# A change to a kernel

A Trainium2 kernel in raw Bass. Each change is traced through the code before it is run; then its result is given, and at the end why.

## The inputs

From the reference program:

~~~python
D_MODEL = 1024
BATCH = 1
SEQ = 512
DEPTH = 1
D_MIX = D_MODEL
A_HEADS = 8
A_HEAD_DIM = 64
A_WIDTH = A_HEADS * A_HEAD_DIM
IDX_HEADS = 8
IDX_DIM = 32
TOPK_MAX = 256
B_HEADS = 8
B_NOPE_DIM = 64
B_ROPE_DIM = 32
B_V_DIM = 64
B_WIDTH = B_HEADS * B_V_DIM
Q_LORA = 256
KV_LORA = 128
ROPE_THETA = 10000.0
Q_BLOCK = 128
DEEPNORM_ALPHA = (2 * DEPTH) ** 0.25
DEEPNORM_BETA = (8 * DEPTH) ** -0.25
LN_EPS = 1e-5
RMS_EPS = 1e-6
IN_SPLITS = (A_WIDTH, A_WIDTH, A_WIDTH, A_WIDTH, IDX_HEADS * IDX_DIM, IDX_DIM, IDX_HEADS,
             Q_LORA, KV_LORA, B_ROPE_DIM, B_WIDTH)
D_IN = sum(IN_SPLITS)
kernel_name = "hymba_dsa_mla_deepnorm_layer"
_drawn_inputs = setup_inputs
def setup_inputs(seed: int = 0) -> dict:
    key = jax.random.key(seed)
    ks = jax.random.split(key, 10)
    x = jax.random.normal(ks[0], (BATCH, SEQ, D_MODEL), jnp.float32)
    positions = jnp.broadcast_to(jnp.arange(SEQ, dtype=jnp.int32), (BATCH, SEQ))
    col_scale = jnp.concatenate([
        jnp.ones((2 * A_WIDTH,), jnp.float32),
        jnp.full((A_WIDTH,), DEEPNORM_BETA, jnp.float32),
        jnp.ones((D_IN - 3 * A_WIDTH,), jnp.float32)])
    w_in = jax.random.normal(ks[1], (DEPTH, D_MODEL, D_IN), jnp.float32) * (D_MODEL ** -0.5) * col_scale
    q_norm_g = 1.0 + 0.01 * jax.random.normal(ks[2], (DEPTH, Q_LORA), jnp.float32)
    w_uq = jax.random.normal(ks[3], (DEPTH, Q_LORA, B_HEADS * (B_NOPE_DIM + B_ROPE_DIM)), jnp.float32) * (Q_LORA ** -0.5)
    kv_norm_g = 1.0 + 0.01 * jax.random.normal(ks[4], (DEPTH, KV_LORA), jnp.float32)
    ukv_scale = jnp.concatenate([jnp.ones((B_NOPE_DIM,), jnp.float32),
                                 jnp.full((B_V_DIM,), DEEPNORM_BETA, jnp.float32)])
    w_ukv = (jax.random.normal(ks[5], (DEPTH, KV_LORA, B_HEADS, B_NOPE_DIM + B_V_DIM), jnp.float32)
             * (KV_LORA ** -0.5) * ukv_scale).reshape(DEPTH, KV_LORA, B_HEADS * (B_NOPE_DIM + B_V_DIM))
    w_out = jax.random.normal(ks[6], (DEPTH, D_MIX, D_MODEL), jnp.float32) * (D_MIX ** -0.5) * DEEPNORM_BETA
    ln_g = 1.0 + 0.01 * jax.random.normal(ks[7], (DEPTH, D_MODEL), jnp.float32)
    ln_b = 0.01 * jax.random.normal(ks[8], (DEPTH, D_MODEL), jnp.float32)
    return {"x": x, "positions": positions, "w_in": w_in, "q_norm_g": q_norm_g,
            "w_uq": w_uq, "kv_norm_g": kv_norm_g, "w_ukv": w_ukv, "w_out": w_out,
            "ln_g": ln_g, "ln_b": ln_b}
def setup_inputs(seed=0):
    import zlib
    import numpy as np
    out = dict(_drawn_inputs(seed))
    spreads = {}
    factors = {'q_norm_g': 8.0, 'w_uq': 3.33, 'kv_norm_g': 8.0, 'ln_g': 5.73, 'ln_b': 5.982}
    for name, (base, spread) in spreads.items():
        noise = np.random.default_rng([zlib.crc32(name.encode()), seed]).standard_normal(out[name].shape)
        drawn = base * np.exp(spread * noise) if base else spread * noise
        out[name] = __import__('jax').numpy.asarray(drawn.astype(out[name].dtype))
    for name, factor in factors.items():
        out[name] = (out[name] * factor).astype(out[name].dtype)
    return out
~~~

## The kernel

This version passes the check below. Parts that the changes do not touch are left out, as marked.

~~~python
import numpy as np
import concourse.bass as bass
from concourse import mybir
from contextlib import ExitStack
P = 128
SEQ, D_MODEL = 512, 1024
TT = SEQ // P
KT = D_MODEL // P
A_HEADS, A_DIM = 8, 64
A_WIDTH = A_HEADS * A_DIM
IDX_HEADS, IDX_DIM = 8, 32
TOP_K = min(256, SEQ // 4)
# ... lines 13 to 16 left out
ALPHA = 2 ** 0.25
LN_EPS, RMS_EPS = 1e-5, 1e-6
BANK = 512
FREQ_A, FREQ_B = A_DIM // 2, ROPE_D // 2
NEG = -3.0e38
TAKEN = -3.3e38
def build(nc, x, xT, positions, pos_row, freqs, w_in, q_norm_g, w_uq, kv_norm_g, w_ukv, w_out, ln_g, ln_b, out):
# ... lines 24 to 27 left out
    N_LAT = Q_LORA + KV_LORA + ROPE_D
# ... lines 29 to 31 left out
    G_IDX, G_LAT, G_Q, G_K, G_V, G_GA, G_GB = range(7)
# ... lines 33 to 44 left out
    LOADS = [None if q in SPLIT_LOADS else w_cols(*FRONT[2 * q], FRONT[2 * q][1] + 2) for q in range(KT)]
    LOADS += [w_cols(g, 2 * q, 2 * q + 2) for g in range(G_Q, NG) for q in range(KT // 2)]
    C_UQN = 2 * len(LOADS)
# ... lines 48 to 50 left out
    C_UKN = 2 * len(LOADS)
# ... lines 52 to 54 left out
    LOADS += [(w_out_v[:, k], BANK) for k in range(KT)]
    RING = 8
# ... lines 57 to 59 left out
    def loaded(c):
        q = c // 2
        return 16 * sum(2 if r in SPLIT_LOADS and r >= 2 else 1 for r in range(q % RPAIR, q + 1, RPAIR))
# ... lines 63 to 69 stand in the diff
    NPASS = 2 * TT
    BLOCKS = [(0, 3), (1, 2)]
    A_RANK = [v for block in BLOCKS for v in block]
    BLOCK_UNITS = 2 * HEADS
    TURN_RANK = [0, 1, 2, 3]
    def unit(u):
        if u < NU_A:
            n, r = divmod(u, BLOCK_UNITS)
            v, h = BLOCKS[n][r % 2], r // 2
        else:
            v, h = divmod(u, HEADS)
        m = ORDER[v % TT]
        return v, m, h, (m + 1) * P
    def turned_at(u):
        return [w for w, mine in ((u - A_T_LAG, range(NU_A)), (u - T_LAG, range(NU_A, NU))) if w in mine]
    def place_of(u):
        n, r = divmod(u, BLOCK_UNITS)
        start = PLACES[n][r % 2][r // 2 % 5]
        return start, start + unit(u)[3] * 4 / 1024
    def last_user(u):
# ... lines 90 to 96 stand in the diff
    G_AFTER = [turned_at(TURN_AT[i])[-1] for i in range(TT)]
    slots = []
    for u in range(NU):
        if not by_blocks(u):
            slots.append(u)
# ... lines 102 to 109 stand in the diff
    base = -(-nc.sbuf_base // 64) * 64
    def sb(name, kib, shape, dt=f32):
        return nc.alloc_sbuf_tensor_at(name, shape, dt, offset=base + int(kib * 1024))
# ... lines 113 to 116 left out
    w_hi = sb("w_hi", 32, [P, RING, BANK], f32r)
    w_lo = sb("w_lo", 48, [P, RING, BANK], f32r)
    wo_hi = sb("wo_hi", 32, [P, KT, 2, BANK], f32r)
# ... lines 120 to 128 stand in the diff
    ik_lo = sb("ik_lo", 88, [P, SEQ], f32r)
    latT_hi = sb("latT_hi", 80, [P, QL_T + 1, SEQ], f32r)
    latT_lo = sb("latT_lo", 86, [P, QL_T + 1, SEQ], f32r)
    oT0 = sb("oT0", 80, [P, 2, KT, P], f32r)
    wo_early = sb("wo_early", 80, [P, 2, 2, BANK])
    tmp = sb("tmp", 94, [P, 2, BANK])
    qpe_blk = sb("qpe_blk", 94, [P, B_HEADS, TT, ROPE_D])
    y = sb("y", 94, [P, D_MODEL])
# ... lines 137 to 151 left out
    kbT = sb("kbT", 114, [B_QK, B_HEADS, SEQ])
    kb_hi = sb("kb_hi", 154, [B_QK, B_HEADS, 2 * P], f32r)
# ... lines 154 to 162 stand in the diff
    lat_tok = sb("lat_tok", 143, [P, TT, N_LAT])
    gate = sb("gate", 138, [P, TT, D_MODEL])
    warm = sb("warm", 154, [P, P])
# ... lines 166 to 173 stand in the diff
    probsT = [sb(f"probsT{u}", place_of(u)[0], [P, unit(u)[3]]) for u in range(NU_A)]
    causal = sb("causal", 194, [P, SEQ])
    score = sb("score", 196, [P, (2 + 3 + 4) * P])
# ... lines 177 to 183 stand in the diff
    def wo_lo(k, half):
        return wo_lo_a[:, (C_OUT + 2 * k + half) % RING] if k < KT // 2 else wo_lo_b[:, k - KT // 2, half]
# ... lines 186 to 201 left out
    with ExitStack() as ctx:
        ps = ctx.enter_context(nc.psum_tensor("ps", [P, 8, BANK], f32))
        acc, side = ps[:, 0:4], ps[:, 4:8]
        ps_o, ps_y, ps_s, ps_pT = ps[:, 0:2], ps[:, 2:4], ps[:, 4:6], ps[:, 6:8]
        def sem(name):
            return ctx.enter_context(nc.semaphore(name))
# ... lines 208 to 210 left out
        pos_loaded, norm_g_loaded, ln_loaded = sem("pos_loaded"), sem("norm_g_loaded"), sem("ln_loaded")
        early_loaded = [sem(f"early_loaded{i}") for i in range(2)]
        raw_b_loaded = [sem(f"raw_b_loaded{i}") for i in range(KT // 2)]
        xres_loaded = [sem(f"xres_loaded{i}") for i in range(2)]
# ... lines 215 to 226 left out
        acc_read = [sem(f"acc_read{i}") for i in range(4)]
# ... lines 228 to 240 left out
        q_hi_ready, k_hi_ready = sem("q_hi_ready"), sem("k_hi_ready")
        bias_ready = sem("bias_ready")
# ... lines 243 to 250 stand in the diff
        ob_ps_read = sem("ob_ps_read")
        o_ps_read, gate_a_scaled, gate_a_turned = sem("o_ps_read"), sem("gate_a_scaled"), sem("gate_a_turned")
        rinv_a_ready = sem("rinv_a_ready")
        oT_hi_ready, oT_lo_ready = sem("oT_hi_ready"), sem("oT_lo_ready")
        out_ps_ready, out_ps_read, y_ready = sem("out_ps_ready"), sem("out_ps_read"), sem("y_ready")
# ... lines 256 to 261 left out
        F_LOGIT = F_IK + 1
        LOGITS = [(m, (h,)) for m in (2, 3) for h in range(IDX_HEADS)] + [(1, (h, h + 4)) for h in range(4)]
        LOGITS_USED = [sum(len(heads) for m, heads in LOGITS[:i + 1]) for i in range(len(LOGITS))]
        F_LAT = F_LOGIT + len(LOGITS)
# ... lines 266 to 270 left out
        A_END = A_VB + TT
# ... lines 272 to 277 left out
        ACC_LAST = [last_seen(range(A_END), b) - (2 if b == 0 else 0) for b in range(4)]
        SIDE_LAST = [last_seen(range(F_END), b) for b in range(4)]
        def wait_chunk_used(eng, c):
            g, k = divmod(c, KT)
            if c < N_MIXED - 1:
                eng.wait_ge(chunk_used, c + 1)
            elif c == N_MIXED - 1:
                eng.wait_ge(acc_ready, TT)
            elif c < 2 * KT - 1:
                eng.wait_ge(chunk_used, c)
            elif c == 2 * KT - 1:
                eng.wait_ge(side_ready, TT)
            elif k < KT - 1:
                eng.wait_ge(chunk_used, (KT - 1) * g + k + 1)
            else:
                eng.wait_ge(acc_ready, TT * (ACC_GROUP[g] + 1))
# ... lines 294 to 298 left out
        def wait_tok(eng, g, m):
            if g == G_LAT:
                eng.wait_ge(side_read[m], 2)
            else:
                eng.wait_ge(acc_read[m], acc_seen(TT * ACC_GROUP[g] + m) + 2)
        def low_part(eng, src, dst, h):
# ... lines 305 to 311 stand in the diff
        def by_dve(u):
            return u < NU_A and u % 2 == 0
        def wait_copied(eng, u):
            n = sum(by_dve(w) for w in range(u + 1))
            if by_dve(u):
                eng.wait_ge(probsT_copied_dve, n)
            else:
                eng.wait_ge(probsT_copied, u + 1 - n - sum(by_blocks(w) for w in range(u + 1)))
        def copy_free(eng, u):
            if u < NU_A:
# ... lines 322 to 335 stand in the diff
                return gate[:, m, 0:A_WIDTH].rearrange("p (a b) -> p a b", a=4)
            return gate[:, :, A_WIDTH + m * P:A_WIDTH + (m + 1) * P]
        def oa_bank(v):
            return (ps_o, ps_y)[A_RANK.index(v) // 2][:, A_RANK.index(v) % 2]
        def oT_low(eng, i, b):
            dst = (oT0, oT1)[i % 2]
            n = SPLIT_ORDER.index((i, b))
            eng.wait_ge(oT_hi_ready, n + 1)
            if n > 0:
                eng.wait_ge(oT_lo_ready, n)
            eng.tensor_tensor(dst[:, 1, 4 * b:4 * b + 4, :], oT_src(i, b), dst[:, 0, 4 * b:4 * b + 4, :],
                              ALU.subtract).then_inc(oT_lo_ready, 1)
# ... lines 348 to 353 left out
        def _(sp):
            def load(q):
                if q >= RPAIR:
                    sp.wait_ge(w_lo_ready, 2 * (q - RPAIR) + 2)
                s = 2 * (q % RPAIR)
                if q in SPLIT_LOADS:
                    for c in (2 * q, 2 * q + 1):
                        g, k = FRONT[c]
                        src, n = w_cols(g, k, k + 1)
# ... lines 363 to 365 left out
                else:
                    src, n = LOADS[q]
# ... lines 368 to 402 left out
            sp.wait_ge(q_low_ready, A_HEADS)
            for a in range(P // SQ):
                place(a, kbT[NOPE:B_QK, 0:1, :], kpe_blk, kpe_placed)
            def load_early(k):
                if k >= KT // 2 + 2:
                    sp.wait_ge(wo_hi_ready, 2 * WO_ORDER.index(k - 2) + 2)
                sp.dma_start(wo_early[:, k % 2], w_out_v[:, k]).then_inc(early_loaded[k % 2], 16)
            for k in range(1, KT // 2):
                load(C_OUT // 2 + k)
            sp.wait_ge(acc_ready, A_VB)
            sp.wait_ge(kpe_placed, 16 * P // SQ)
            sp.dma_start(kbT[NOPE:B_QK, 1:B_HEADS, :],
                         kbT[NOPE:B_QK, 0:1, :].broadcast_to([ROPE_D, B_HEADS - 1, SEQ])).then_inc(kpe_copied, 16)
            load_early(KT // 2)
            sp.wait_ge(qpe_blocked, TT)
            load(C_OUT // 2)
            for a in range(P // SQ):
                place(a, qbT[NOPE:B_QK, :, :], qpe_blk[:, :, :, :].rearrange("p h m t -> p (h m) t"), qpe_placed)
            sp.wait_ge(acc_ready, A_END)
            for k in range(KT // 2 + 1, KT):
                load_early(k)
# ... lines 424 to 447 stand in the diff
            pool.memset(warm[:, :], 0.0).then_inc(warm_ready, 1)
# ... lines 449 to 467 left out
            def rotate_first_keys():
# ... lines 469 to 473 left out
                src, t1, t2 = (v.rearrange("p (a f) -> p a f", a=2)
# ... lines 475 to 516 left out
            for m in range(TT):
# ... lines 518 to 523 left out
                src, t1, t2 = (v.rearrange("p (h a f) -> p h a f", a=2, f=FREQ_B)
# ... lines 525 to 574 left out
            def root(i):
                pool.wait_ge(var_ready, i + 1)
                pool.tensor_tensor(rstd, aggr[:, 2:3], minus_half[:, 0:1], ALU.pow).then_inc(rstd_ready, 1)
            def split_queries():
                t = slice(ORDER[PARTS_OF % TT] * P, (ORDER[PARTS_OF % TT] + 1) * P)
                hi = qb_parts[:, :, SEQ - P:SEQ]
                pool.wait_ge(scores_ready, NU_A + HEADS)
# ... lines 582 to 588 left out
            def split_keys(h):
                keys = slice(0, 2 * P)
                pool.wait_ge(scores_ready, NU_A + HEADS + h + 1)
# ... lines 592 to 594 left out
            pool.wait_ge(pv_done, NU_A)
            split_queries()
            for h in range(HEADS // 2):
                split_keys(h)
# ... lines 599 to 607 stand in the diff
            pool.tensor_tensor(y_last[:, cols], y_last[:, cols], lnb[:, cols], ALU.add).then_inc(last_ready, 1)
        @block.scalar
        def _(act):
# ... lines 611 to 627 left out
            def evac_group(g):
# ... lines 629 to 635 left out
                if g == G_LAT:
                    for m in range(TT):
# ... lines 638 to 641 left out
                        src = side[:, m, front_cols(G_LAT, m).stop - front_cols(G_LAT, m).start - N_LAT:][:, 0:N_LAT]
# ... lines 643 to 658 left out
            def relu_unit(i):
                m, heads = LOGITS[i]
                n, N = F_LOGIT + i, len(heads) * (m + 1) * P
# ... lines 662 to 672 left out
            def high_parts(src, dst, i, done):
                for a in range(2):
                    rows = slice(A_DIM * a, A_DIM * (a + 1))
# ... lines 676 to 720 left out
            def exp_unit(u):
                N = unit(u)[3]
# ... lines 723 to 725 left out
            for first, dst in ((A_QN, qbT), (A_KN, kbT)):
                for p in range(4):
                    act.wait_ge(acc_ready, first + p + 1)
                    act.activation(dst[0:NOPE, 2 * p, :], acc[0:NOPE, p], ACT.Copy).then_inc(acc_read[p], 1)
# ... lines 730 to 732 left out
            def copy_vb(m):
                act.wait_ge(acc_ready, A_VB + m + 1)
                act.activation(vb[:, m, :], acc[:, m], ACT.Copy).then_inc(acc_read[m], 2)
            def copy_probsT(u):
                N = unit(u)[3]
                act.wait_ge(transposed, slot_of[u] + 1)
                dst = copy_free(act, u)
# ... lines 740 to 746 stand in the diff
                if i == 0 and b == 0:
                    act.wait_ge(wo_hi_ready, 2 * KT)
                if i >= 2 and b == 0:
                    act.wait_ge(out_ps_ready, 2 * (i - 1))
                if b == 0:
                    act.wait_ge(o_ps_read, TURN_RANK.index(i) + 1)
                else:
                    act.wait_ge(ob_ps_read, i + 1)
                act.activation((oT0, oT1)[i % 2][:, 0, 4 * b:4 * b + 4, :], oT_src(i, b), ACT.Copy).then_inc(oT_hi_ready, 1)
            def turn_gate(i):
                n = slot_of[i,]
                act.wait_ge(transposed, n + 1)
                act.activation(gate[:, ORDER[i], 0:A_WIDTH], ps_pT[:, n % 2], ACT.Copy).then_inc(gate_a_turned, 1)
            for u in range(NU + T_LAG):
# ... lines 761 to 768 left out
                for t in range(1, TT - 1):
                    if u == HIGH_AT[t]:
                        copy_oT_hi(t, 0)
                if 2 <= u < A_HALF_AT:
# ... lines 773 to 776 left out
                if u == HIGH_AT[0]:
                    copy_oT_hi(0, 0)
# ... lines 779 to 788 stand in the diff
            act.wait_ge(last_centred, 1)
            act.wait_ge(rstd_ready, TT)
            act.activation(y_last[:, cols], y_last[:, cols], ACT.Copy, scale=rstd).then_inc(last_scaled, 1)
            act.wait_ge(last_ready, 1)
            act.dma_start(out[ORDER[TT - 1] * P:(ORDER[TT - 1] + 1) * P, cols], y_last[:, cols]).then_inc(stored, 16)
        @block.vector
        def _(dve):
# ... lines 796 to 862 left out
            for m in range(TT):
                wait_tok(dve, G_LAT, m)
                for j, (a, b) in enumerate(((0, Q_LORA), (Q_LORA, Q_LORA + KV_LORA))):
                    src = lat_tok[:, m, a:b]
# ... lines 867 to 885 left out
            for i, (m, heads) in enumerate(LOGITS):
                N = (m + 1) * P
# ... lines 888 to 932 left out
            def mask_unit(u):
                v, m, h, N = unit(u)
                a = v < TT
                bias = spans[m - 1] if a and m > 0 else causal[:, SEQ - N:SEQ]
                scale = (A_DIM if a else B_QK) ** -0.5
                dve.wait_ge(scores_ready, u + 1)
# ... lines 939 to 945 stand in the diff
                                       scalar=3.0e38, op0=ALU.add, op1=ALU.min,
                                       accum_out=neg_max[:, u % 8:u % 8 + 1]).then_inc(masked_ready, 1)
            for first, dst in ((A_QN, qbT), (A_KN, kbT)):
                for p in range(4):
                    dve.wait_ge(acc_ready, first + p + 1)
                    V.tensor_copy(dst[0:NOPE, 2 * p + 1, :], acc[NOPE:P, p]).then_inc(acc_read[p], 1)
                if first == A_QN:
                    for u in range(2):
                        mask_unit(u)
            def copy_probsT(u):
                dve.wait_ge(transposed, slot_of[u] + 1)
                V.tensor_copy(copy_free(dve, u), ps_pT[:, slot_of[u] % 2, 0:unit(u)[3]]).then_inc(probsT_copied_dve, 1)
            def row_sums_a(n):
                dve.wait_ge(probs_ready, BLOCK_UNITS * (n + 1))
                if n > 0:
                    dve.wait_ge(gate_a_scaled, 2 * n)
                V.reciprocal(rinv_a, row_sum[:, BLOCK_UNITS * n:BLOCK_UNITS * (n + 1)]).then_inc(rinv_a_ready, 1)
            def gate_oaT(v):
                half = gate[:, ORDER[v], 0:A_WIDTH]
                dve.wait_ge(gate_a_turned, TURN_RANK.index(v) + 1)
                dve.wait_ge(pv_done, BLOCK_UNITS * (A_RANK.index(v) // 2 + 1))
                V.tensor_tensor(half, oa_bank(v), half, ALU.mult).then_inc(o_ps_read, 1)
            def normalise_b(u):
                N, c = unit(u)[3], sum_col(u)
                dve.wait_ge(probs_ready, u + 1)
                if by_blocks(u):
# ... lines 972 to 986 stand in the diff
                    for p in range(4):
                        wait_tok(dve, G_GB, p)
                dve.wait_ge(pv_done, NU_A + HEADS * (i + 1))
                V.tensor_tensor(oT_src(i, 1), ps_o[:, i % 2].rearrange("p (a b) -> p a b", a=4), oT_src(i, 1),
                                ALU.mult).then_inc(ob_ps_read, 1)
            def ln_residual(i, b):
                cols, v = PIECES[i][b], held(i, b)
                src = out_ps(i, b)
                if b == 0:
                    dve.wait_ge(xres_loaded[i % 2], 16 * (i // 2 + 1))
# ... lines 997 to 1003 stand in the diff
                for a in range((cols.stop - cols.start) // n):
                    at = 6 * (cols.start // n + a)
                    step(V.bn_stats(stats[:, at:at + 6], v[:, a * n:(a + 1) * n]))
            def ln_stats(i):
                dve.wait_ge(dve_step, count[0])
                after(V.bn_aggr(aggr[:, 0:2], stats[:, 0:12 if i < TT - 1 else 24]))
                V.tensor_scalar(aggr[:, 2:3], aggr[:, 1:2], LN_EPS, None, ALU.add).then_inc(var_ready, 1)
            def ln_centre(i, b):
                cols, v = PIECES[i][b], held(i, b)
                if i == 0 and b == 0:
                    dve.wait_ge(ln_loaded, 32)
                ins = V.scalar_tensor_tensor(out=v, in0=v, scalar=aggr[:, 0:1], in1=lng[:, cols], op0=ALU.subtract, op1=ALU.mult)
                if i == TT - 1 and b == 2:
                    ins.then_inc(last_centred, 1)
                else:
                    step(ins)
            def ln_scale(i, b):
                cols, v = PIECES[i][b], y_of(i)
                dve.wait_ge(dve_step, count[0])
                dve.wait_ge(rstd_ready, i + 1)
# ... lines 1024 to 1033 stand in the diff
                if u == NU_A + 1:
                    row_sums_a(1)
                if u >= 2:
                    mask_unit(u)
                if by_blocks(u - T_LAG):
                    turn_blocks(u - T_LAG)
# ... lines 1040 to 1052 left out
                for t in range(1, TT - 1):
                    if u == HIGH_AT[t] + 1:
                        oT_low(V, t, 0)
                for t in range(TT - 2):
# ... lines 1057 to 1076 stand in the diff
                    ln_residual(t, b)
                ln_stats(t)
                for b in pieces if t < TT - 1 else (2, 0, 1):
                    ln_centre(t, b)
                for b in pieces if t < TT - 1 else (0, 1):
                    ln_scale(t, b)
        @block.tensor
        def _(pe):
            mm = nc.tensor.matmul
# ... lines 1086 to 1089 left out
            def front_bank(g, m):
                cols = front_cols(g, m)
                return (acc if g == G_IDX else side)[:, m, 0:cols.stop - cols.start]
            def mixed_chunks():
                for step in range(N_MIXED + LO_LAG):
# ... lines 1095 to 1102 left out
                    if c >= 0:
# ... lines 1104 to 1106 left out
                        for m in front_tiles(g):
                            t, cols = slice(m * P, (m + 1) * P), front_cols(g, m)
# ... lines 1109 to 1114 left out
            def latent_chunks():
                for c in range(N_MIXED, 2 * KT):
# ... lines 1117 to 1119 left out
                    for m in range(TT):
                        t, cols = slice(m * P, (m + 1) * P), front_cols(G_LAT, m)
# ... lines 1122 to 1156 left out
            def idx_transposes(n):
# ... lines 1158 to 1162 left out
                bank = fill(n)
# ... lines 1164 to 1171 left out
            def idx_logits(i):
                banks = [fill(F_LOGIT + i + b) for b in range(4)]
                m, rounds = LOGITS[i][0], len(LOGITS[i][1])
                N, t = (m + 1) * P, slice((m - 1) * P, m * P)
# ... lines 1176 to 1178 left out
                for a in range(rounds):
                    for j, (x, y) in enumerate(((iq_hi, ik_hi), (iq_hi, ik_lo), (iq_lo, ik_hi))):
                        for b in range(4):
                            h = LOGITS[i + b][1][a]
                            rows = slice(IDX_DIM * (h % 4), IDX_DIM * (h % 4 + 1))
# ... lines 1184 to 1186 left out
            def lat_transposes():
                pe.wait_ge(lat_normed, 2 * TT)
                for t in range(QL_T + 1):
                    bank = fill(F_LAT + t)
# ... lines 1191 to 1224 left out
            for p in range(4):
                pe.wait_ge(acc_read[p], acc_seen(A_QN + p))
                for t in range(QL_T):
                    s, cols = (C_UQN + t) % RING, slice(p * P, (p + 1) * P)
# ... lines 1229 to 1231 left out
            def scores(u):
                v, m, h, N = unit(u)
# ... lines 1234 to 1268 left out
            for p in range(4):
                pe.wait_ge(acc_read[p], acc_seen(A_KN + p))
                s, cols = C_UKN % RING, slice(p * P, (p + 1) * P)
                products(acc[:, p], ((w_hi[:, s, cols], latT_hi[:, QL_T, :]), (w_hi[:, s, cols], latT_lo[:, QL_T, :]),
                                     (w_lo[:, s, cols], latT_hi[:, QL_T, :])), True, True).then_inc(acc_ready, 1)
            def values_b(n):
                m, j = divmod(n, 3)
                if j == 0:
                    pe.wait_ge(acc_read[m], acc_seen(A_VB + m))
# ... lines 1278 to 1282 left out
            def slot(n):
                if n < 2:
                    pe.wait_ge(side_read[2 + n], SIDE_LAST[2 + n])
                elif not isinstance(slots[n - 2], int):
                    pe.wait_ge(gate_a_turned, TURN_RANK.index(slots[n - 2][0]) + 1)
                else:
                    wait_copied(pe, slots[n - 2])
                return ps_pT[:, n % 2]
            def transposes(u):
# ... lines 1292 to 1340 stand in the diff
                                ins.then_inc(pv_done, 1)
            def gate_transposes(i):
                m = ORDER[i]
                bank = slot(slot_of[i,])
                pe.wait_ge(gate_a_scaled, A_RANK.index(i) + 1)
                for j in range(4):
                    ins = nc.tensor.transpose(bank[:, j * P:(j + 1) * P], gate[:, m, j * P:(j + 1) * P], ident[:, :])
                ins.then_inc(transposed, 1)
            def out_products(i, a, z):
                last, steps = i == TT - 1, out_steps(i)
                for n in range(a, z):
                    b, k, j = steps[n]
                    first, final = n == steps.index((b, 0, 0)), n == steps.index((b, KT - 1, 2))
                    cols = PIECES[i][b]
                    half, wcols = cols.start // BANK, slice(cols.start % BANK, cols.start % BANK + cols.stop - cols.start)
                    if b == 0 and j in (0, 2) and k in (0, KT // 2):
                        pe.wait_ge((oT_hi_ready, None, oT_lo_ready)[j], SPLIT_ORDER.index((i, int(k > 0))) + 1)
                    if i == 0 and n in (0, 3 * KT):
                        pe.wait_ge(w_lo_ready, C_OUT + (KT if n == 0 else 2 * KT))
                    if first:
                        if last:
                            if b < 2:
                                pe.wait_ge(masked_ready, NU)
                            else:
# ... lines 1365 to 1390 stand in the diff
                for n, at_u in enumerate(VB_AT):
                    if u == at_u:
                        values_b(n)
# ... lines 1394 to 1415 stand in the diff
FIRST_KEYS_AT = 19
PET_AT = [12, 12, 12, 12]
WO_ORDER = (1, 3, 4, 0, 2, 5, 6, 7)
VB_AT = [2, 2, 2, 4, 4, 6, 6, 8, 10, 14, 16, 18]
TURN_AT = [28, 36, 38, 44]
# ... lines 1421 to 1427 stand in the diff
def kernel(**inputs):
    import concourse.bacc as bacc
# ... lines 1430 to 1461 left out
~~~

## The check

Each version is built for the chip and then run in the instruction-level simulator with its race detector on. The run must end, and the outputs must be finite and agree with the reference within bounds. A version can fail by a data race, a semaphore race, a deadlock, NaN or inf, wrong values, a read of memory that it has not written, or a refusal by the build. The simulator fills memory that was never written with NaN and refuses most reads of bytes that still belong to an earlier tile.

## Change 1, to the kernel above

~~~diff
--- before.py
+++ after.py
@@ -63,7 +63,7 @@
     ACC_GROUP = {g: n for n, g in enumerate((G_IDX, G_Q, G_K, G_V, G_GA, G_GB))}
     ORDER = [3, 2, 1, 0]
     SQ = 32
-    TURNED = 2 * TT - 2
+    TURNED = (TT + 1, TT + 2, TT + 3)
     HEADS = A_HEADS
     NU_A = TT * HEADS
     NU = 2 * NU_A
@@ -90,7 +90,9 @@
         a, b = place_of(u)
         return max([w for w in range(u) if place_of(w)[0] < b and a < place_of(w)[1]], default=None)
     def by_blocks(u):
-        return unit(u)[0] == TURNED
+        return unit(u)[0] in TURNED
+    def block_count(u):
+        return sum(by_blocks(w) for w in range(u + 1))
     def sum_col(u):
         v, m, h, N = unit(u)
         return HEADS * (A_RANK.index(v) if v < TT else v) + h
@@ -102,8 +104,7 @@
         for i in range(TT):
             if u == G_AFTER[i]:
                 slots.append((i,))
-    SPLIT_ORDER = [(0, 0), (0, 1), (1, 0), (1, 1), (2, 0), (3, 0), (2, 1), (3, 1)]
-    OUT_AT = [NU_A + HEADS * (i + 1) + OT_AT + 2 for i in range(TT)]
+    SPLIT_ORDER = [(0, 0), (0, 1), (1, 0), (2, 0), (1, 1), (3, 0), (2, 1), (3, 1)]
     PIECES = [[slice(0, BANK), slice(BANK, D_MODEL)]] * (TT - 1) + [[slice(0, BANK), slice(BANK, BANK + BANK // 2),
                                                                     slice(BANK + BANK // 2, D_MODEL)]]
     slot_of = {x: n for n, x in enumerate(slots)}
@@ -120,9 +121,9 @@
     w_raw = sb("w_raw", 64, [P, RING, BANK])
     wo_lo_a = sb("wo_lo_a", 64, [P, RING, BANK], f32r)
     qpe_tok = sb("qpe_tok", 76, [P, TT, B_HEADS * ROPE_D])
-    x_res = sb("x_res", 178, [P, 2, D_MODEL])
-    lng = sb("lng", 186, [P, D_MODEL])
-    lnb = sb("lnb", 190, [P, D_MODEL])
+    x_res = [sb("x_res0", 202.75, [P, D_MODEL]), sb("x_res1", 182, [P, D_MODEL])]
+    lng = sb("lng", 88, [P, D_MODEL])
+    lnb = sb("lnb", 196, [P, D_MODEL])
     iq_hi = sb("iq_hi", 80, [P, 2, SEQ - P], f32r)
     iq_lo = sb("iq_lo", 83, [P, 2, SEQ - P], f32r)
     ik_hi = sb("ik_hi", 86, [P, SEQ], f32r)
@@ -154,9 +155,8 @@
     kb_parts = sb("kb_parts", 114, [B_QK, B_HEADS, SEQ], f32r)
     qb_parts = sb("qb_parts", 0, [B_QK, B_HEADS, SEQ], f32r)
     PARTS_OF = NPASS - 2
-    NB = (ORDER[TURNED % TT] + 1) * P // SQ // 4
-    turn_st = sb("turn_st", 170, [P, 4, HEADS, NB, SQ])
-    turn_pT = sb("turn_pT", 162, [P, 4, HEADS, NB, SQ])
+    turn_st = {v: sb(f"turn_st{v}", kib, [P, 4, HEADS, ORDER[v % TT] + 1, SQ]) for v, kib in zip(TURNED, (182, 174, 186))}
+    turn_pT = {v: sb(f"turn_pT{v}", kib, [P, 4, HEADS, ORDER[v % TT] + 1, SQ]) for v, kib in zip(TURNED, (162, 162, 190))}
     relu = sb("relu", 130, [P, 4, BANK])
     vb = sb("vb", 130, [P, TT, B_HEADS * V_DIM])
     idx_tok = sb("idx_tok", 138, [P, TT, N_IDX])
@@ -166,8 +166,7 @@
     va = sb("va", 154, [P, TT, A_WIDTH])
     qaT = sb("qaT", 162, [P, A_HEADS, SEQ], f32r)
     oT1 = sb("oT1", 24, [P, 2, KT, P], f32r)
-    probsT_b = [sb(f"probsT_b{j}", kib, [P, BANK]) for j, kib in enumerate((162, 164, 166, 168, 170, 172, 174, 176, 88, 90, 196, 198))]
-    short_b = [sb(f"short_b{n}", 88 + n / 2, [P, unit(NU - HEADS + n)[3]]) for n in range(HEADS)]
+    probsT_b = [sb(f"probsT_b{j}", kib, [P, BANK]) for j, kib in enumerate((162, 164, 166, 168, 170, 172, 174, 176))]
     probs = sb("probs", 16, [P, NPROBS, BANK])
     trig_tmp = sb("trig_tmp", 178, [P, 2, TT * FREQ_B])
     rope_tmp = sb("rope_tmp", 114, [P, 2, TT, (IDX_HEADS + 1) * IDX_DIM])
@@ -177,7 +176,7 @@
     trig = sb("trig", 200.5, [P, 2, TT, FREQ_B])
     ident = sb("ident", 202, [P, P])
     kpe_tok = sb("kpe_tok", 202.5, [P, TT, ROPE_D])
-    small = sb("small", 203, [P, 256])
+    small = sb("small", 206.8125, [P, 256])
     pos_i = sb("pos_i", 204, [P, TT], i32)
     freq_sb = sb("freq_sb", 204.25, [P, 2 + FREQ_B])
     kpe_blk = sb("kpe_blk", 204.5, [P, TT, ROPE_D])
@@ -243,8 +242,8 @@
         scores_ready, masked_ready, probs_ready = sem("scores_ready"), sem("masked_ready"), sem("probs_ready")
         transposed, probsT_copied, probsT_copied_dve = sem("transposed"), sem("probsT_copied"), sem("probsT_copied_dve")
         pv_done = sem("pv_done")
-        sums_b_ready, scaled_b, blocks_turned, blocks_placed = (sem("sums_b_ready"), sem("scaled_b"), sem("blocks_turned"),
-                                                                sem("blocks_placed"))
+        sums_b_ready, scaled_b, blocks_turned = sem("sums_b_ready"), sem("scaled_b"), sem("blocks_turned")
+        blocks_placed = {v: sem(f"blocks_placed{v}") for v in TURNED}
         qb_hi_ready, qb_low_ready = sem("qb_hi_ready"), sem("qb_low_ready")
         kb_hi_ready, kb_low_ready = sem("kb_hi_ready"), sem("kb_low_ready")
         rinv_ready, normalised = sem("rinv_ready"), sem("normalised")
@@ -305,7 +304,7 @@
             rows, low = slice(A_DIM * (h % 2), A_DIM * (h % 2 + 1)), slice(A_DIM * (1 - h % 2), A_DIM * (2 - h % 2))
             return eng.tensor_tensor(dst[low, h, :], src[rows, h // 2, :], dst[rows, h, :], ALU.subtract)
         def out_ps(i, b):
-            bank = (ps_s[:, 0], ps_s[:, 1], ps_o[:, 0])[b] if i == TT - 1 else ps_y[:, b]
+            bank = (ps_s[:, 0], ps_s[:, 1], ps_o[:, 0])[b] if i == TT - 1 else (ps_pT if i == 1 else ps_y)[:, b]
             return bank[:, 0:PIECES[i][b].stop - PIECES[i][b].start]
         def held(i, b):
             return out_ps(i, b) if i == TT - 1 and b < 2 else y_of(i)[:, PIECES[i][b]]
@@ -322,14 +321,17 @@
                 if last_user(u) is not None:
                     eng.wait_ge(pv_done, HEADS * (last_user(u) // HEADS + 1))
                 return probsT[u][:, :]
-            if u >= NU - HEADS:
-                eng.wait_ge(pv_done, NU_A + 2 * HEADS)
-            elif u >= NU_A + len(probsT_b):
-                eng.wait_ge(pv_done, HEADS * ((u - len(probsT_b)) // HEADS + 1))
             return probsT_of(u)
         def probsT_of(u):
-            n = u - (NU - HEADS)
-            return short_b[n][:, :] if n >= 0 else probsT_b[(u - NU_A) % len(probsT_b)][:, 0:unit(u)[3]]
+            return probsT_b[u - NU_A][:, 0:unit(u)[3]]
+        def place_blocks(eng, v, rows):
+            eng.wait_ge(blocks_turned, block_count(HEADS * (v + 1) - 1))
+            if v < NPASS - 1:
+                eng.wait_ge(pv_done, NU_A + HEADS * (v - TT))
+            for c in rows:
+                for a in range(4):
+                    eng.dma_start(turn_pT[v][SQ * c:SQ * (c + 1), a],
+                                  turn_st[v][SQ * a:SQ * (a + 1), c]).then_inc(blocks_placed[v], 16)
         def oT_src(i, b):
             m = ORDER[i]
             if b == 0:
@@ -424,24 +426,29 @@
             sp.wait_ge(scores_ready, NU_A)
             for k in range(KT // 2, KT):
                 sp.dma_start(wo_raw_b[:, k - KT // 2], w_out_v[:, k]).then_inc(raw_b_loaded[k - KT // 2], 16)
-            sp.dma_start(lng[:, :], ln_g.broadcast_to([P, D_MODEL])).then_inc(ln_loaded, 16)
-            sp.dma_start(lnb[:, :], ln_b.broadcast_to([P, D_MODEL])).then_inc(ln_loaded, 16)
-            for i in range(2):
+            def load_rows(i):
                 m = ORDER[i]
-                sp.dma_start(x_res[:, i, :], x[m * P:(m + 1) * P, :]).then_inc(xres_loaded[i], 16)
-            for i, m in enumerate(ORDER):
-                if i == 1:
-                    sp.wait_ge(blocks_turned, HEADS)
-                    sp.wait_ge(pv_done, NU_A + 2 * HEADS)
-                    for c in range(4):
-                        for a in range(4):
-                            sp.dma_start(turn_pT[SQ * c:SQ * (c + 1), a], turn_st[SQ * a:SQ * (a + 1), c]).then_inc(blocks_placed, 16)
+                sp.dma_start(x_res[i % 2][:, :], x[m * P:(m + 1) * P, :]).then_inc(xres_loaded[i % 2], 16)
+            def store_rows(i):
+                m = ORDER[i]
                 for b, cols in enumerate(PIECES[i][0:2]):
                     sp.wait_ge(y_ready, 2 * i + b + 1)
                     sp.dma_start(out[m * P:(m + 1) * P, cols], y_of(i)[:, cols]).then_inc(stored, 16)
-                if i + 2 < TT:
-                    m2 = ORDER[i + 2]
-                    sp.dma_start(x_res[:, i, :], x[m2 * P:(m2 + 1) * P, :]).then_inc(xres_loaded[i], 16)
+            load_rows(0)
+            sp.wait_ge(pv_done, NU_A)
+            sp.dma_start(lng[:, :], ln_g.broadcast_to([P, D_MODEL])).then_inc(ln_loaded, 16)
+            sp.dma_start(lnb[:, :], ln_b.broadcast_to([P, D_MODEL])).then_inc(ln_loaded, 16)
+            place_blocks(sp, TT + 1, range(4))
+            sp.wait_ge(blocks_placed[TT + 1], 16 * 16)
+            load_rows(1)
+            store_rows(0)
+            place_blocks(sp, TT + 2, range(2))
+            load_rows(2)
+            place_blocks(sp, TT + 3, range(2))
+            store_rows(1)
+            load_rows(3)
+            for i in (2, 3):
+                store_rows(i)
             sp.wait_ge(stored, 16 * sum(len(pieces) for pieces in PIECES))
         @block.gpsimd
         def _(pool):
@@ -599,9 +606,9 @@
             oT_low(pool, 0, 1)
             for h in range(HEADS // 2, HEADS):
                 split_keys(h)
-            for i in range(1, TT - 2):
-                oT_low(pool, i, 1)
-            for i in range(TT):
+            root(0)
+            oT_low(pool, 1, 1)
+            for i in range(1, TT):
                 root(i)
             cols = PIECES[TT - 1][2]
             pool.wait_ge(last_scaled, 1)
@@ -740,7 +747,7 @@
                 act.activation(dst, ps_pT[:, slot_of[u] % 2, 0:N], ACT.Copy).then_inc(probsT_copied, 1)
             def scale_b(u):
                 N, n = unit(u)[3], u % HEADS
-                act.wait_ge(sums_b_ready, n + 1)
+                act.wait_ge(sums_b_ready, block_count(u))
                 act.activation(probs[:, u % NPROBS, 0:N], probs[:, u % NPROBS, 0:N], ACT.Copy,
                                scale=rinv[:, n:n + 1]).then_inc(scaled_b, 1)
             def copy_oT_hi(i, b):
@@ -779,10 +786,13 @@
                 for t in range(TT):
                     if u == TURN_AT[t]:
                         turn_gate(t)
-                if 0 < i < TT - 1 and j == OT_AT + 1:
-                    copy_oT_hi(i - 1, 1)
-                if u == NU:
-                    copy_oT_hi(TT - 1, 0)
+                for t in range(TT - 2):
+                    if u == GATE_B_AT[t] + 1:
+                        copy_oT_hi(t, 1)
+                if u == PLACE_AT:
+                    place_blocks(act, TT + 2, range(2, 4))
+            copy_oT_hi(TT - 1, 0)
+            place_blocks(act, TT + 3, range(2, 4))
             copy_oT_hi(TT - 2, 1)
             copy_oT_hi(TT - 1, 1)
             cols = PIECES[TT - 1][2]
@@ -939,7 +949,7 @@
                 if u == 0:
                     dve.wait_ge(bias_ready, 1)
                 if by_blocks(u - NPROBS):
-                    dve.wait_ge(blocks_turned, (u - NPROBS) % HEADS + 1)
+                    dve.wait_ge(blocks_turned, block_count(u - NPROBS))
                 elif u >= NPROBS:
                     dve.wait_ge(transposed, slot_of[u - NPROBS] + 1)
                 V.tensor_tensor_reduce(out=probs[:, u % NPROBS, 0:N], in0=ps_s[:, u % 2, 0:N], in1=bias, scale=-scale,
@@ -972,15 +982,17 @@
                     V.reciprocal(rinv[:, u % 8:u % 8 + 1], row_sum[:, c:c + 1]).then_inc(sums_b_ready, 1)
                     return
                 V.reciprocal(rinv[:, u % 8:u % 8 + 1], row_sum[:, c:c + 1]).then_inc(rinv_ready, 1)
-                dve.wait_ge(rinv_ready, u - NU_A + 1 - (HEADS if u >= (TURNED + 1) * HEADS else 0))
+                dve.wait_ge(rinv_ready, u - NU_A + 1)
                 V.tensor_scalar(probs[:, u % NPROBS, 0:N], probs[:, u % NPROBS, 0:N], rinv[:, u % 8:u % 8 + 1], None,
                                 ALU.mult).then_inc(normalised, 1)
             def turn_blocks(u):
-                N, h = unit(u)[3], u % HEADS
-                dve.wait_ge(scaled_b, h + 1)
-                if h == 0:
+                v, m, h, N = unit(u)
+                dve.wait_ge(scaled_b, block_count(u))
+                if h == 0 and v == TT + 2:
                     dve.wait_ge(pv_done, NU_A + HEADS)
-                V.transpose(turn_st[:, :, h].rearrange("p c j t -> p j c t"),
+                if h == 0 and v == TT + 3:
+                    dve.wait_ge(blocks_placed[TT + 1], 16 * 16)
+                V.transpose(turn_st[v][:, :, h].rearrange("p c j t -> p j c t"),
                             probs[:, u % NPROBS, 0:N].rearrange("p (j c t) -> p j c t", c=4, t=SQ)).then_inc(blocks_turned, 1)
             def gate_obT(i):
                 if i == 0:
@@ -997,7 +1009,7 @@
                     if 0 < i < TT - 1:
                         dve.wait_ge(stored, 32 * i)
                 dve.wait_ge(out_ps_ready, 2 * i + b + 1)
-                V.scalar_tensor_tensor(out=v, in0=x_res[:, i % 2, cols], scalar=ALPHA, in1=src,
+                V.scalar_tensor_tensor(out=v, in0=x_res[i % 2][:, cols], scalar=ALPHA, in1=src,
                                        op0=ALU.mult, op1=ALU.add).then_inc(out_ps_read, 1)
                 dve.wait_ge(out_ps_read, 2 * i + b + 1)
                 n = BANK if i < TT - 1 else BANK // 2
@@ -1024,10 +1036,9 @@
                 V.scalar_tensor_tensor(out=v[:, cols], in0=held(i, b), scalar=rstd, in1=lnb[:, cols],
                                        op0=ALU.mult, op1=ALU.add).then_inc(y_ready, 1)
             def ln_schedule(t):
-                u = OUT_AT[t]
-                return [(u + 6, lambda: ln_residual(t, 0)), (u + 8, lambda: ln_residual(t, 1)), (u + 9, lambda: ln_stats(t)),
-                        (u + 9, lambda: ln_centre(t, 0)), (u + 10, lambda: ln_centre(t, 1)),
-                        (u + 10, lambda: ln_scale(t, 0)), (u + 11, lambda: ln_scale(t, 1))]
+                takes = (lambda: ln_residual(t, 0), lambda: ln_residual(t, 1), lambda: ln_stats(t), lambda: ln_centre(t, 0),
+                         lambda: ln_centre(t, 1), lambda: ln_scale(t, 0), lambda: ln_scale(t, 1))
+                return list(zip(LN_AT[t], takes))
             for u in range(NU):
                 if u - NORM_LAG >= NU_A:
                     normalise_b(u - NORM_LAG)
@@ -1057,20 +1068,22 @@
                     for at_u, take in ln_schedule(t):
                         if at_u == u:
                             take()
-                if 0 < i < TT - 1 and j == OT_AT:
-                    gate_obT(i - 1)
+                for t in range(TT - 2):
+                    if u == GATE_B_AT[t]:
+                        gate_obT(t)
+            for u in range(NU, NU + T_LAG):
+                if u - NORM_LAG < NU:
+                    normalise_b(u - NORM_LAG)
+                turn_blocks(u - T_LAG)
             late = [take for at_u, take in ln_schedule(TT - 3) if at_u >= NU]
-            for u in range(NU - NORM_LAG, NU):
-                normalise_b(u)
-            for take in late[:-2]:
+            oT_low(V, TT - 1, 0)
+            late[0]()
+            gate_obT(TT - 2)
+            oT_low(V, TT - 2, 1)
+            for take in late[1:]:
                 take()
-            oT_low(V, TT - 1, 0)
-            for take in late[-2:]:
-                take()
-            for t in range(TT - 2, TT):
-                gate_obT(t)
-            for t in range(TT - 2, TT):
-                oT_low(V, t, 1)
+            gate_obT(TT - 1)
+            oT_low(V, TT - 1, 1)
             for t in range(TT - 2, TT):
                 pieces = range(len(PIECES[t]))
                 for b in pieces:
@@ -1292,49 +1305,44 @@
                 v, m, h, N = unit(u)
                 bank = slot(slot_of[u])
                 pe.wait_ge(*((probs_ready, u + 1) if u < NU_A else
-                             (normalised, u - NU_A + 1 - (HEADS if u >= (TURNED + 1) * HEADS else 0))))
+                             (normalised, u - NU_A + 1)))
                 for j in range(m + 1):
                     ins = nc.tensor.transpose(bank[:, j * P:(j + 1) * P], probs[:, u % NPROBS, j * P:(j + 1) * P], ident[:, :])
                 ins.then_inc(transposed, 1)
-            def outputs(u):
-                v, m, h, N = unit(u)
-                if v < TT:
-                    if u % HEADS < HEADS - 1:
-                        return
-                    if u % BLOCK_UNITS == HEADS - 1:
-                        for b in range(2):
-                            bank = 2 * (u // BLOCK_UNITS) + b
-                            pe.wait_ge(acc_read[bank], ACC_LAST[bank])
-                        for t in range(TT):
-                            wait_tok(pe, G_V, t)
-                    for w in (u - 7, u - 6, u - 3, u - 2):
-                        v, m, h, N = unit(w)
+            def outputs_a(u):
+                if u % HEADS < HEADS - 1:
+                    return
+                if u % BLOCK_UNITS == HEADS - 1:
+                    for b in range(2):
+                        bank = 2 * (u // BLOCK_UNITS) + b
+                        pe.wait_ge(acc_read[bank], ACC_LAST[bank])
+                    for t in range(TT):
+                        wait_tok(pe, G_V, t)
+                for w in (u - 7, u - 6, u - 3, u - 2):
+                    v, m, h, N = unit(w)
+                    for a in range(2):
+                        wait_copied(pe, w + 2 * a)
+                    for j in range(m + 1):
                         for a in range(2):
-                            wait_copied(pe, w + 2 * a)
-                        for j in range(m + 1):
-                            for a in range(2):
-                                ins = mm(oa_bank(v)[A_DIM * a:A_DIM * (a + 1), h // 2 * P:(h // 2 + 1) * P],
-                                         va[:, j, (h + a) * A_DIM:(h + a + 1) * A_DIM],
-                                         probsT[w + 2 * a][:, j * P:(j + 1) * P], start=(j == 0), stop=(j == m))
-                                if j == m:
-                                    ins.then_inc(pv_done, 1)
-                    return
-                if h < HEADS - 1 or v == NPASS - 2:
-                    return
-                for w in range(u - (2 * HEADS if v == NPASS - 1 else HEADS) + 1, u, 2):
-                    v, m, h, N = unit(w)
+                            ins = mm(oa_bank(v)[A_DIM * a:A_DIM * (a + 1), h // 2 * P:(h // 2 + 1) * P],
+                                     va[:, j, (h + a) * A_DIM:(h + a + 1) * A_DIM],
+                                     probsT[w + 2 * a][:, j * P:(j + 1) * P], start=(j == 0), stop=(j == m))
+                            if j == m:
+                                ins.then_inc(pv_done, 1)
+            def outputs_b(v):
+                for w in range(HEADS * v, HEADS * (v + 1), 2):
+                    _, m, h, N = unit(w)
                     i = v - TT
                     if h == 0:
                         pe.wait_ge(*((o_ps_read, TURN_RANK.index(A_RANK[i]) + 1) if i < 2 else (ob_ps_read, i - 1)))
-                    if v == TURNED:
-                        if h == 0:
-                            pe.wait_ge(blocks_placed, 16 * 16)
-                    else:
+                        if v in TURNED:
+                            pe.wait_ge(blocks_placed[v], 16 * 16)
+                    if v not in TURNED:
                         for a in range(2):
                             wait_copied(pe, w + a)
                     for j in range(m + 1):
                         for a in range(2):
-                            pT = turn_pT[:, :, h + a, j] if v == TURNED else probsT_of(w + a)[:, j * P:(j + 1) * P]
+                            pT = turn_pT[v][:, :, h + a, j] if v in TURNED else probsT_of(w + a)[:, j * P:(j + 1) * P]
                             ins = mm(ps_o[A_DIM * a:A_DIM * (a + 1), i % 2, h // 2 * P:(h // 2 + 1) * P],
                                      vb[:, j, (h + a) * V_DIM:(h + a + 1) * V_DIM], pT, start=(j == 0), stop=(j == m))
                             if j == m:
@@ -1365,26 +1373,24 @@
                                 pe.wait_ge(ob_ps_read, TT - 1)
                         elif i == 0:
                             pe.wait_ge(o_ps_read, TURN_RANK.index(A_RANK[2 + b]) + 1)
+                        elif i == 1:
+                            pe.wait_ge(gate_a_turned, TT)
+                            wait_copied(pe, NU_A + HEADS - 1)
                         else:
-                            pe.wait_ge(out_ps_read, 2 * i - 1 + b)
+                            pe.wait_ge(out_ps_read, b + 1)
                     o, w = ((0, wo_hi[:, k, half]), (0, wo_lo(k, half)), (1, wo_hi[:, k, half]))[j]
                     ins = mm(out_ps(i, b), oT[i % 2][:, o, k, :], w[:, wcols], start=first, stop=final)
                     if final:
                         ins.then_inc(out_ps_ready, 1)
             oT = (oT0, oT1)
             NSTEP = 6 * KT
-            per = NSTEP // HEADS
-            for u in range(NU + PV_LAG):
-                if 2 <= u < NU:
+            for u in range(NU):
+                if u >= 2:
                     scores(u)
-                if 0 <= u - A_HALF_AT < 8:
-                    out_products(0, 3 * (u - A_HALF_AT), 3 * (u - A_HALF_AT + 1))
-                if 0 <= u - OUT_AT[0] - 2 < 6:
-                    out_products(0, 3 * KT + 4 * (u - OUT_AT[0] - 2), 3 * KT + 4 * (u - OUT_AT[0] - 1))
-                if 0 <= u - OUT_AT[1] < HEADS:
-                    out_products(1, per * (u - OUT_AT[1]), per * (u - OUT_AT[1] + 1))
-                if 0 <= u - OUT_AT[2] < 6:
-                    out_products(2, 4 * (u - OUT_AT[2]), 4 * (u - OUT_AT[2] + 1))
+                for i, first, per, a, z in FILL:
+                    n = a + per * (u - first)
+                    if a <= n < z:
+                        out_products(i, n, min(n + per, z))
                 for w in turned_at(u):
                     if not by_blocks(w):
                         transposes(w)
@@ -1394,22 +1400,25 @@
                 if u == TURN_AT[0]:
                     gate_transposes(0)
                 if 0 <= u - A_PV_LAG < NU_A:
-                    outputs(u - A_PV_LAG)
-                if u - PV_LAG >= NU_A:
-                    outputs(u - PV_LAG)
+                    outputs_a(u - A_PV_LAG)
+                for i in range(TT - 2):
+                    if u == PV_AT[i]:
+                        outputs_b(TT + i)
                 for t in range(1, TT):
                     if u == TURN_AT[t]:
                         gate_transposes(t)
             last_first, last_all = 3 * KT // 2, 3 * KT * len(PIECES[TT - 1])
+            out_products(1, NSTEP - 6, NSTEP)
+            outputs_b(NPASS - 2)
             out_products(TT - 1, 0, last_first)
+            outputs_b(NPASS - 1)
             out_products(TT - 2, NSTEP // 2, NSTEP)
             out_products(TT - 1, last_first, last_all)
 NWARM = 9
 LO_LAG = 1
-T_LAG, PV_LAG = 3, 5
+T_LAG = 3
 NORM_LAG = 2
 NPROBS = 4
-OT_AT = 4
 POS_ROWS_AT, Q_TURN_AT, K_TURN_AT = 6, 19, 23
 ROWS_AT, Q_HIGH_AT, K_HIGH_AT = 2, 3, 2
 Q_LOW_AT = 45
@@ -1421,7 +1430,12 @@
 GATE_AT = [28, 37, 39, 45]
 A_T_LAG, A_PV_LAG = 3, 5
 A_HALF_AT = 40
-HIGH_AT = [35, 50, 57]
+HIGH_AT = [35, 46, 54]
+PV_AT = [44, 57]
+GATE_B_AT = [44, 58]
+PLACE_AT = 59
+LN_AT = [(52, 54, 55, 55, 56, 57, 58), (63, 64, 65, 65, 66, 66, 67)]
+FILL = [(0, 40, 3, 0, 24), (0, 48, 4, 24, 48), (1, 48, 2, 0, 12), (1, 54, 6, 12, 24), (2, 56, 5, 0, 24), (1, 61, 6, 24, 42)]
 Q_ROTATE_AT = [32, 35, 38, 41]
 PLACES = [[(24, 26, 28, 30, 88), (92, 92.5, 93, 201, 201.5)],
           [(30, 24, 25.5, 27, 28.5), (91, 88, 89, 92, 93)]]
~~~

### Trace

1. The hunks, in order.
- `TURNED` becomes passes 5, 6, 7; `block_count` is new.
- `SPLIT_ORDER` swaps (1,1) and (2,0); `OUT_AT` goes.
- SBUF: x_res, lng, lnb, turn_st/turn_pT and small move; probsT_b keeps only its first eight places; short_b goes.
- `blocks_placed` becomes one semaphore per pass.
- `out_ps(1, b)` moves from ps_y to ps_pT (banks 6, 7).
- `copy_free` loses its probsT_b waits; `place_blocks` is new.
- SP's tail is rewritten, Pool's tail reordered.
- ACT: `scale_b` counts, `copy_oT_hi` times, two placements.
- DVE: counts, `turn_blocks`, the LN schedule, the tail.
- PE: `outputs_a`/`outputs_b`, `FILL`, waits for tile 1, the tail. Then constants.

2. Sizes. A turn buffer is 4·8·(m+1)·32·4 B: pass 5 (m=2) 12 KiB, pass 6 8 KiB, pass 7 4 KiB. turn_st5 is 182–194, turn_st6 174–182, turn_st7 186–190. turn_pT5 is 162–174, turn_pT6 162–170, turn_pT7 190–194. x_res1 is 182–186, x_res0 202.75–206.75, lng 88–92, lnb 196–200. The old NB equals m+1, so the transpose shapes keep their meaning.

3. Top of SBUF: small ends at 206.8125 + 1 = 207.8125 KiB = 212800 B above `base`. The Trainium skill's SBUF page gives about 208 KiB usable, so there is little room for what `base` takes of it. `nc.sbuf_base` is not printed, so this stays a small build risk.

4. Is turn_pT5 written over live probsT_b? `place_blocks` waits `pv_done` NU_A+8 = 40, which is `outputs_b(4)` finished. Is turn_st6 (174–182) over probsT_b6 and 7? `if h == 0 and v == TT + 2` waits `pv_done` 40. turn_pT6 over turn_pT5 waits `pv_done` 48. turn_st7 over turn_st5 waits `blocks_placed[TT + 1]` 256. turn_pT7 also lies on turn_st5: its placement needs `blocks_turned` 24, and DVE reaches that only after the 256 wait. All are ordered.

5. x_res1 lies on turn_st5. SP waits `blocks_placed[TT + 1]` 256 before `load_rows(1)`. `load_rows(2)` follows `store_rows(0)`, hence y_ready 2, after tile 0's residual read; `load_rows(3)` follows y_ready 4. x_res0 covers kpe_tok, pos_i, freq_sb and kpe_blk: SP has waited kpe_placed and then scores_ready 32, which come after the rotated keys. small has moved clear of it. lng covers probsT places 88–92, and lnb covers score; both loads stand behind `pv_done` 32, after every A mask and product.

6. Placement counts. Each pass has 4·4 DMAs of 16 = 256. Pass 5 is all on SP; passes 6 and 7 are split 8 on SP and 8 on ACT. Every wait asks for the full 256, as the DMA page requires, and each pass has its own semaphore, so no later pass can fill an earlier count.

7. Block counts. Unit 40 gives 1, unit 47 gives 8, unit 48 gives 9, unit 63 gives 24. `mask_unit(44)` waits `blocks_turned` 1, turned in DVE trip 43. The last mask, 63, needs unit 59, turned at 62. rinv column 0 is rewritten by unit 48 in trip 50, after `turn_blocks(40)` waited scaled_b 1. Units 61–63 are turned in trips 64–66 of the new drain loop. ACT's call of `scale_b` is left out; its loop runs to NU+3.

8. ps_pT for tile 1. `slots` ends with pass 4 and gate 3, because passes 5–7 take no slot. Transposes of unit 39 come at u=42 and the last gate at 44. The first tile-1 product is at 48, behind `gate_a_turned` 4 and `wait_copied(39)`: probsT_copied 40−16 = 24. Pass-4 copies are all on ACT, whose queue is strict FIFO, so 24 covers unit 38 too. Both banks are free.

9. Other banks. Tile 2 starts in ps_y at u=56 and waits `out_ps_read` b+1, the residual reads of tile 0 in DVE trips 52 and 54. Pass 6 re-enters ps_o0 after ob_ps_read 1, pass 7 ps_o1 after 2, and tile 3's third piece ps_o0 after 3. DVE reads ps_pT0 for tile 1 at 63 while PE writes ps_pT1, a different bank.

10. `FILL`. Tile 0 runs steps 0–23 at u 40–47 and 24–47 at 48–53. Tile 1 runs 0–11 at 48–53, 12–23 at 54–55, 24–41 at 61–63, then 42–47. Tile 2 runs 0–23 at 56–60, the last slice clipped by `min(n + per, z)`, and 24–47 in the tail. None is skipped or repeated.
Does tile 1 meet k≥4 before step 24? That would wait on oT_hi 5 at u=54, while pass 5's products come at 57: a cycle. `out_steps` is left out. The old residual times for tile 1, u+6 and u+8 at six steps per unit, match finals at steps 35 and 47, the half-by-half order, but do not prove it.

11. Split order. ACT copies (0,0)@35, (0,1)@45, (1,0)@46, (2,0)@54, (1,1)@59, then (3,0), (2,1), (3,1): equal to `SPLIT_ORDER`. Low parts: Pool (0,0) and (0,1), DVE (1,0)@47 and (2,0)@55, Pool (1,1), DVE (3,0), (2,1), (3,1); each waits for n predecessors. (2,0) overwrites oT0 behind out_ps_ready 2 (PE u=53); (3,0) overwrites oT1 behind 4. (1,0) writes oT1 over old probsT places 24 up: `o_ps_read` 2 includes `gate_oaT(1)`, which waited pv_done 32.

12. Can the chain stall? PE 57 needs blocks_placed5, from DVE trip 50 and pv_done 40 (PE 44). DVE 58 `gate_obT(1)` needs pv_done 48 from PE 57. ACT 59 needs ob_ps_read 2 and blocks_turned 16, both from DVE 58. SP's `store_rows(0)` needs y_ready 2 from DVE 58; the rstd for it comes from Pool, which runs `root(0)` before `oT_low(pool, 1, 1)`, and var_ready 1 comes at DVE 55. No cycle here.

13. Tail. PE finishes tile 1 (out_ps_ready 4); ACT copies (3,0) and places pass 7; DVE's `oT_low(V, TT - 1, 0)` waits hi 6 and lo 5, the latter from Pool. `outputs_b(6)` needs SP's and ACT's halves, both issued beforehand. `gate_obT(2)` and (2,1) precede PE's `out_products(TT - 2, ...)`. `late[1:]` holds stats, centres and scales of tile 1; `root(1)` supplies rstd_ready 2. SP's `store_rows(1)` follows its pass-7 placement, which needs only blocks_turned 24, already given. `ln_residual(2, 0)` waits stored 64, reachable. Total stored is 8·16+16 = 144 = 16·9.

14. Weighing. The riskiest new access is tile 1 in ps_pT, closed by `pe.wait_ge(gate_a_turned, TT)` with `wait_copied(pe, NU_A + HEADS - 1)`. The reused turn buffers close as well. What remains is the unseen `out_steps(1)` order (a deadlock if piece by piece) and the small margin at the top of SBUF. No printed line fails, so a pass is forecast.

Verdict before the run: it passes the check (chance of passing: 80 in 100).

### Result

The version passed the check. It also gave the right result on a Trainium2 chip.

## Why change 1 passed

A near version failed with a data race:

~~~text
RaceCondition: Single-core race (core 0)
WRITE(turn_st6_93) without proper synchronization with prior op WRITE(x_res_59) that updates xres_loaded0 to 16, but this WRITE only waited on xres_loaded0 >= 0. The prior op is SDMA packets on HWDGE queue of SP (qSPDynamicHW) engines 0,1,2,3,4,5,6,7,8,9,10,11,12,13,14,15 (#79 on engine 0).
Prior Instruction I-294 :  SP DMACopy out=[dt.float32@x_res_59_set:[[2048, 128], [1, 1024]]] in=[dt.float32@in_x_set+393216:[[1024, 128], [1, 1024]]] queue=qSPDynamicHW mode=Copy oob_is_err=True cce_op=AluOpType.bypass single_packet=False ant_dge_precooked=True  update:S[xres_loaded0]+=16
[cut]
~~~

From that version to this one:

~~~diff
--- before.py
+++ after.py
@@ -122,5 +122,5 @@
     wo_lo_a = sb("wo_lo_a", 64, [P, RING, BANK], f32r)
     qpe_tok = sb("qpe_tok", 76, [P, TT, B_HEADS * ROPE_D])
-    x_res = sb("x_res", 178, [P, 2, D_MODEL])
+    x_res = [sb("x_res0", 202.75, [P, D_MODEL]), sb("x_res1", 182, [P, D_MODEL])]
     lng = sb("lng", 88, [P, D_MODEL])
     lnb = sb("lnb", 196, [P, D_MODEL])
@@ -177,5 +177,5 @@
     ident = sb("ident", 202, [P, P])
     kpe_tok = sb("kpe_tok", 202.5, [P, TT, ROPE_D])
-    small = sb("small", 203, [P, 256])
+    small = sb("small", 206.8125, [P, 256])
     pos_i = sb("pos_i", 204, [P, TT], i32)
     freq_sb = sb("freq_sb", 204.25, [P, 2 + FREQ_B])
@@ -429,5 +429,5 @@
             def load_rows(i):
                 m = ORDER[i]
-                sp.dma_start(x_res[:, i % 2, :], x[m * P:(m + 1) * P, :]).then_inc(xres_loaded[i % 2], 16)
+                sp.dma_start(x_res[i % 2][:, :], x[m * P:(m + 1) * P, :]).then_inc(xres_loaded[i % 2], 16)
             def store_rows(i):
                 m = ORDER[i]
@@ -444,5 +444,4 @@
             store_rows(0)
             place_blocks(sp, TT + 2, range(2))
-            sp.wait_ge(blocks_placed[TT + 2], 16 * 16)
             load_rows(2)
             place_blocks(sp, TT + 3, range(2))
@@ -1011,5 +1010,5 @@
                         dve.wait_ge(stored, 32 * i)
                 dve.wait_ge(out_ps_ready, 2 * i + b + 1)
-                V.scalar_tensor_tensor(out=v, in0=x_res[:, i % 2, cols], scalar=ALPHA, in1=src,
+                V.scalar_tensor_tensor(out=v, in0=x_res[i % 2][:, cols], scalar=ALPHA, in1=src,
                                        op0=ALU.mult, op1=ALU.add).then_inc(out_ps_read, 1)
                 dve.wait_ge(out_ps_read, 2 * i + b + 1)
~~~

The place most easily broken is pass 6's turn buffer. `turn_st` for pass 6 starts at 174 KiB and takes 8 KiB, so it spans 174–182. `load_rows(0)` is issued early, and DVE first waits on `xres_loaded[0]` in `ln_residual(0, 0)` at trip 52. `turn_blocks(48)` already writes the buffer in trip 51, waiting only on `scaled_b` and `pv_done` 40.

In the near version `x_res` was one tensor at 178, so its row 0 covered 178–182. The message names this pair. The prior write has row step 2048 and source offset 393216 = 384·1024, which is `ORDER[0]` = 3, and the turn had waited only on `xres_loaded0 >= 0`. Even a finished load would have been overwritten before its read in trip 52.

Here `sb("x_res0", 202.75, [P, D_MODEL])` spans 202.75–206.75, and `small` at 206.8125 makes room. The two no longer share bytes, so `load_rows(2)` needs no wait for pass 6's placements. `x_res1` at 182 still shares bytes with pass 5's turn buffer, and `sp.wait_ge(blocks_placed[TT + 1], 16 * 16)` orders that. The deciding rule, that two buffers need disjoint bytes or proper synchronization between their accesses, comes from the message and the printed offsets.

The trace in hindsight. The forecast was right. Step 2 decided it without saying so: its ranges put x_res0 at 202.75–206.75 and turn_st6 at 174–182. Step 4 tested turn_st6 only against probsT_b6 and 7, and step 5 tested x_res only against turn_st5 and small old buffers, so the separation from turn_st6 was never named as the risk.

Step 10 recounts: finals at 35 and 47 fit four k-tiles of each piece in turn, 12 steps each, with k≥4 from step 24. It rested on `out_steps`, left out. Step 3 rested on the unseen `nc.sbuf_base`, and step 7 on the left-out call of `scale_b`. The pass settles the deadlock doubt of step 10 and the space doubt of step 3; the chip result was also right.

To carry over. When a change lays a new scratch buffer by fixed offset, compare its byte range with every buffer loaded early and read late, and find the wait that orders each overlapping pair or confirm that the ranges are disjoint.
